# A change to a kernel

A Trainium2 kernel in Tile. Each change is traced through the code before it is run; then its result is given, and at the end why.

## The inputs

From the reference program:

~~~python
D_MODEL = 1024
BATCH = 1
SEQ = 1024
DEPTH = 2
A_HEAD_DIM = 64
A_HEADS = D_MODEL // A_HEAD_DIM
D_A = A_HEADS * A_HEAD_DIM
LORA_W = 64
LORA_A = 64
RWKV_GN_EPS = 64e-5
POOL_WINDOWS = (2, 4, 8, 16)
POOL_GROUPS = 4
D_B = 3 * D_MODEL // 4
POOL_CH = D_B // POOL_GROUPS
C_HEAD_DIM = 64
D_C = 3 * D_MODEL // 4
C_HEADS = D_C // C_HEAD_DIM
DILATION_GROUPS = ((128, 1), (512, 4), (2048, 16))
C_HEADS_PER_GROUP = C_HEADS // len(DILATION_GROUPS)
D_C_OUT = C_HEADS_PER_GROUP * C_HEAD_DIM
ROPE_THETA = 10000.0
Q_BLOCK = 128
N_SHIFT = 3 * D_A + 2 * LORA_W + 2 * LORA_A
SPLIT_SIZES = (N_SHIFT, D_A, D_B, D_B, D_C, D_C, D_C, D_C_OUT, D_MODEL, D_MODEL, D_MODEL)
N_IN = sum(SPLIT_SIZES)
DEEPNORM_ALPHA = (2 * DEPTH) ** 0.25
DEEPNORM_BETA = (8 * DEPTH) ** -0.25
LN_EPS = 1e-5
kernel_name = "hybrid_rwkv7_pool_dilated_attn_encoder"
_drawn_inputs = setup_inputs
def setup_inputs(seed: int = 0) -> dict:
    key = jax.random.key(seed)
    ks = jax.random.split(key, 24)
    f32 = jnp.float32
    L = DEPTH
    nrm = lambda kk, shape, s: jax.random.normal(kk, shape, f32) * s
    return {
        "x": nrm(ks[0], (BATCH, SEQ, D_MODEL), 1.0),
        "w_in": nrm(ks[1], (L, D_MODEL, N_IN), D_MODEL ** -0.5),
        "b_in": nrm(ks[2], (L, N_IN), 0.02),
        "rwkv_mu": jax.random.uniform(ks[3], (L, 2, N_SHIFT), f32, 0.0, 0.5),
        "rwkv_w0": jax.random.uniform(ks[4], (L, 2, D_A), f32, -6.0, 1.0),
        "rwkv_w_up": nrm(ks[5], (L, 2, LORA_W, D_A), 0.1),
        "rwkv_a0": nrm(ks[6], (L, 2, D_A), 0.5),
        "rwkv_a_up": nrm(ks[7], (L, 2, LORA_A, D_A), 0.1),
        "rwkv_k_k": 0.85 + nrm(ks[8], (L, D_A), 0.05),
        "rwkv_k_a": 1.0 + nrm(ks[9], (L, D_A), 0.05),
        "rwkv_r_k": nrm(ks[10], (L, A_HEADS, A_HEAD_DIM), 0.1),
        "rwkv_gn_g": 1.0 + nrm(ks[11], (L, D_A), 0.05),
        "rwkv_gn_b": nrm(ks[12], (L, D_A), 0.02),
        "pool_w": nrm(ks[13], (L, POOL_GROUPS, POOL_CH, POOL_CH), POOL_CH ** -0.5),
        "pool_b": nrm(ks[14], (L, D_B), 0.02),
        "pool_scale": 1.0 + nrm(ks[15], (L, D_B), 0.05),
        "proj_a": nrm(ks[16], (L, D_A, D_MODEL), DEEPNORM_BETA * D_A ** -0.5),
        "proj_b": nrm(ks[17], (L, D_B, D_MODEL), DEEPNORM_BETA * D_B ** -0.5),
        "proj_c": nrm(ks[18], (L, D_C_OUT, D_MODEL), DEEPNORM_BETA * D_C_OUT ** -0.5),
        "w_out": nrm(ks[19], (L, D_MODEL, D_MODEL), DEEPNORM_BETA * D_MODEL ** -0.5),
        "ln_g": 1.0 + nrm(ks[20], (L, D_MODEL), 0.05),
        "ln_b": nrm(ks[21], (L, D_MODEL), 0.02),
    }
def setup_inputs(seed=0):
    import zlib
    import numpy as np
    out = dict(_drawn_inputs(seed))
    spreads = {}
    factors = {'b_in': 8.0,
     'rwkv_w_up': 8.0,
     'rwkv_a0': 3.933,
     'rwkv_a_up': 3.141,
     'rwkv_k_k': 30.3,
     'rwkv_k_a': 8.0,
     'rwkv_r_k': 2.836,
     'rwkv_gn_g': 8.0,
     'rwkv_gn_b': 34.794,
     'pool_b': 8.0,
     'pool_scale': 8.0,
     'proj_c': 7.073}
    for name, (base, spread) in spreads.items():
        noise = np.random.default_rng([zlib.crc32(name.encode()), seed]).standard_normal(out[name].shape)
        drawn = base * np.exp(spread * noise) if base else spread * noise
        out[name] = __import__('jax').numpy.asarray(drawn.astype(out[name].dtype))
    for name, factor in factors.items():
        out[name] = (out[name] * factor).astype(out[name].dtype)
    return out
~~~

## The kernel

This version passes the check below. Parts that the changes do not touch are left out, as marked.

~~~python
from contextlib import ExitStack
import numpy as np
import concourse.bass as bass
import concourse.tile as tile
from concourse import mybir
from concourse._compat import with_exitstack
F32 = mybir.dt.float32
F32R = mybir.dt.float32r
F16 = mybir.dt.float16
AF = mybir.ActivationFunctionType
ALU = mybir.AluOpType
AX = mybir.AxisListType
PSUM = bass.MemoryType.PSUM
DRAM = bass.MemoryType.DRAM
DEPTH, S, D = 2, 1024, 1024
ZA, PB, ZB, QC, KC, VC, ZC, GA, GB, GC = 3328, 4352, 5120, 5888, 6656, 7424, 8192, 8448, 9472, 10496
CDEC = -0.5 * float(np.exp(-0.5))
ALPHA = float((2 * DEPTH) ** 0.25)
# ... lines 19 to 22 left out
for _n, _w in (("ident", 128), ("ones", 128), ("pedge", 102), ("mscf", 128), ("mscb", 128), ("scf", 256), ("scb", 256),
# ... lines 24 to 29 left out
def make_consts():
# ... lines 31 to 34 left out
    put("ident", np.eye(128, dtype=np.float32))
# ... lines 36 to 44 left out
    for nm, b in (("lvf", 0), ("lvb", 1)):
        ms = []
        for m in (1, 2, 4, 8, 16, 32):
            if b == 0:
                ms.append(((s // m) % 2 == 1) & (t // m == s // m - 1))
            else:
                ms.append(((s // m) % 2 == 0) & (t // m == s // m + 1))
# ... lines 52 to 70 left out
    j = np.arange(256)[None, :]
    for n, off in (("am0", 0), ("am1", 64), ("am2", 128)):
        put(n, np.where(np.abs(j - off - q) <= 64, 0, NEG).astype(np.float32))
    jj = np.arange(128)[None, :]
    put("am3", np.where(jj // 64 == q // 64, 0, NEG).astype(np.float32))
    inv = np.power(np.float32(10000.0), -np.arange(0, 64, 2, dtype=np.float32) / np.float32(64))
    ang = np.arange(1024, dtype=np.float32)[:, None] * inv[None, :].astype(np.float32)
    ang = np.concatenate([ang, ang], 1).T
    sg = np.where(np.arange(64) < 32, -1.0, 1.0).astype(np.float32)[:, None]
    put("cos", two(np.cos(ang)))
    put("sin", two(np.sin(ang) * sg))
# ... lines 82 to 87 stand in the diff
    def __init__(self, fn, steps, needs=(), gives=(), ring=None, chain=True, rows=0.5, side=()):
        self.fn, self.steps, self.needs, self.gives, self.ring, self.chain, self.rows = fn, steps, tuple(needs), tuple(gives), ring, chain, rows
        self.side = side
class Feed:
    def __init__(self, queues):
        self.q = [list(q) for q in queues]
        self.n = sum(t.count for q in self.q for t in q)
        self.th = []
        self.nxt = None
        self.tok = {}
    def work(self):
        return 640.0 * self.n
    def draw(self):
        live = [q for q in self.q if q]
        if not live:
            return None
        for q in live:
            if all(n in self.tok for n in q[0].needs):
# ... lines 106 to 108 left out
        return self.n
    def __getitem__(self, i):
        while len(self.th) <= i:
            if self.nxt is None:
                self.nxt = self.draw()
            self.th += self.nxt
            self.nxt = self.draw()
        return self.th[i]
class Sched:
    def __init__(self):
        self.clock = {"P": 0.0, "D": 0.0, "A": 0.0, "G": 0.0, "S": 0.0}
# ... lines 120 to 147 stand in the diff
        if feed:
            fi = len(streams)
            streams.append(feed)
# ... lines 151 to 164 stand in the diff
                    continue
                th = s[pos[i]]
                if any(n not in self.tok for n in th.needs):
                    continue
                r = rdy[i] if th.chain else 0.0
                for n in th.needs:
                    r = max(r, self.tok[n])
                e = th.steps[0][0] if th.steps else "P"
# ... lines 173 to 186 stand in the diff
                key = (max(0.0, st - now - 30.0) if st >= 0 else -1.0, i)
                if bk is None or key < bk:
                    best, bk = i, key
            if best < 0:
                raise RuntimeError("stuck: " + "; ".join(f"{s[p].fn.__qualname__} {[n for n in s[p].needs if n not in self.tok]}" for s, p in zip(streams, pos) if p < len(s)))
            th = streams[best][pos[best]]
# ... lines 193 to 199 stand in the diff
                LOG(th.fn, th.steps)
            th.fn()
            t = rdy[best] if th.chain else 0.0
            for n in th.needs:
                t = max(t, self.tok[n])
            if th.ring:
                t = max(t, self.rings[th.ring[0]][th.ring[1] - 1])
            p0 = None
            for e, ns in th.steps:
                t = max(t, ck[e])
                if e == "P" and p0 is None:
                    p0 = t
                t = self.pe(t, ns, th.rows) if e == "P" else t + ns
                ck[e] = t if e != "S" else t - 0.8 * ns
                t += HOP
            if LOG is not None:
                MODEL.append((p0, ck["P"]))
            for e, ns in th.side:
                ck[e] = max(ck[e], ck["P"]) + ns
            if th.ring:
                r = self.rings[th.ring[0]]
                for _ in range(th.ring[1]):
                    r.pop(0)
                    r.append(t)
            rdy[best] = max(rdy[best], t)
            for g in th.gives:
                self.tok[g] = t
# ... lines 227 to 231 left out
def trunk(ctx: ExitStack, tc: tile.TileContext, a: dict, out, dbg=None):
    nc = tc.nc
    dbg = dbg or {}
    gp = ctx.enter_context(tc.tile_pool(name="glob", bufs=1))
    wp = ctx.enter_context(tc.tile_pool(name="wts", bufs=2))
    pp = ctx.enter_context(tc.tile_pool(name="par", bufs=1))
    psd = ctx.enter_context(tc.tile_pool(name="psd", bufs=2, space=PSUM))
    psm = ctx.enter_context(tc.tile_pool(name="psm", bufs=2, space=PSUM))
    pst = ctx.enter_context(tc.tile_pool(name="pst", bufs=2, space=PSUM))
    pss = ctx.enter_context(tc.tile_pool(name="pss", bufs=1, space=PSUM))
    dr = ctx.enter_context(tc.tile_pool(name="scr", bufs=1, space=DRAM))
    tt = nc.vector.tensor_tensor
    stt = nc.vector.scalar_tensor_tensor
# ... lines 245 to 249 left out
        return cst[:, o:o + w]
    ident, ones = C("ident"), C("ones")
    eps = gp.tile([128, 4], F32, name="eps")
    nc.vector.memset(eps[:, 0:1], 1e-12)
    nc.vector.memset(eps[:, 1:2], 64e-5)
    nc.vector.memset(eps[:, 2:3], 1e-5)
    nc.vector.memset(eps[:, 3:4], 1.0)
    xh = gp.tile([128, 8, 1024], F32R, name="xh")
    xl = gp.tile([128, 8, 1024], F32R, name="xl")
    oa = dr.tile([1024, 1024], F32, name="oa")
# ... lines 260 to 282 stand in the diff
                 ("gnb", 8), ("pb", 6), ("psc", 6), ("lng", 8), ("lnb", 8)):
        PB_[n] = (_o, r)
        _o += r
    for n, r in (("bh", 90), ("c0", 26), ("w0h", 16), ("a0h", 16), ("ka5", 8), ("ka1", 8), ("gng4", 8), ("gnb4", 8), ("ps4", 6), ("pbs", 6)):
        PB_[n] = (_o, r)
        _o += r
    NCOL = _o
    pc = {}
    def load_params(l):
        t = pp.tile([128, NCOL], F32, tag="pc", name="pc")
        groups = [["b"], ["mu0", "mu1", "w0", "a0", "kk", "ka", "rk", "gng", "gnb"], ["pb", "psc", "lng", "lnb"]]
        rv = lambda ap: ap.rearrange("(r p) -> r p", p=128)
        zv = lambda ap: ap.rearrange("z (r p) -> (z r) p", p=128)
        src = {"b": rv(a["b_in"][l]), "mu0": rv(a["rwkv_mu"][l, 0]), "mu1": rv(a["rwkv_mu"][l, 1]),
# ... lines 297 to 299 left out
               "lng": rv(a["ln_g"][l]), "lnb": rv(a["ln_b"][l])}
        for g in groups:
            st = pp.tile([128, 128], F32, tag="pst", name="pst_")
            r0 = 0
            base = PB_[g[0]][0]
            for n in g:
                r = PB_[n][1]
                nc.sync.dma_start(out=st[r0:r0 + r, :], in_=src[n])
                r0 += r
            ps = psm.tile([128, 128], F32, tag="m", name="psp")
            nc.tensor.transpose(ps[:, 0:r0], st[0:r0, :], ident[0:r0, 0:r0])
            nc.vector.tensor_copy(t[:, base:base + r0], ps[:, 0:r0])
        def P(n, i=0, w=1):
            o, r = PB_[n]
            return t[:, o + i:o + i + w]
# ... lines 315 to 321 left out
        tt(out=all_("c0"), in0=all_("mu0"), in1=all_("mu1"), op=ALU.add)
        ts(out=all_("c0"), in0=all_("c0"), scalar1=-1.0, scalar2=1.0, op0=ALU.mult, op1=ALU.add)
        ts(out=all_("ka1"), in0=all_("ka"), scalar1=-0.5, scalar2=1.0, op0=ALU.mult, op1=ALU.add)
        tt(out=all_("pbs"), in0=all_("pb"), in1=all_("ps4"), op=ALU.mult)
        pc["P"] = P
    def xr(k, h):
        return xh[:, k, h * 512:(h + 1) * 512], xl[:, k, h * 512:(h + 1) * 512]
    class Dense:
# ... lines 330 to 334 left out
        def dma_to(self, i):
            while self.n_dma <= min(i, len(self.pieces) - 1):
                src, k0, n = self.pieces[self.n_dma]
                r = wp.tile([128, 4, 128], F32, tag="wr", name="wr", bufs=3)
# ... lines 339 to 344 left out
        def split_to(self, i):
            while self.n_split <= min(i, len(self.pieces) - 1):
# ... lines 347 to 349 left out
                hi = wp.tile([128, 4, 128], F32R, tag="wh", name="wh", bufs=2)
                lo = wp.tile([128, 4, 128], F32R, tag="wl", name="wl", bufs=2)
                nc.scalar.copy(hi[:, 0:n, :], r[:, 0:n, :])
                nc.gpsimd.tensor_tensor(out=lo[:, 0:n, :], in0=r[:, 0:n, :], in1=hi[:, 0:n, :], op=ALU.subtract)
                self.cur[self.n_split] = (hi, lo)
                self.n_split += 1
        def tile(self, *args, **kw):
            return self.lazy(*args, **kw).thunks()
        def lazy(self, src, nk, rhs, evac, halves=(0, 1), needs=(), **kw):
            b = Bag()
            b.needs, b.count = tuple(needs), nk * len(halves)
            b.thunks = lambda: self.make(src, nk, rhs, evac, halves, needs, **kw)
            return b
        def make(self, src, nk, rhs, evac, halves=(0, 1), needs=(), gives=(), ev=(("A", 570.0),)):
            ids = []
            for k0 in range(0, nk, 4):
                ids.append(len(self.pieces))
                self.pieces.append((src, k0, min(4, nk - k0)))
            st = {}
            out_ = []
            def mm(pi, kk, h):
                def fn():
                    if pi == 0 and kk == 0:
                        st[h] = psd.tile([128, 512], F32, tag="d", name="psdn")
                    if kk == 0 and h == halves[0]:
                        self.split_to(ids[pi])
                        self.dma_to(ids[pi] + 2)
                    if kk == 1 and h == halves[0]:
                        self.split_to(ids[pi] + 1)
                    hi, lo = self.cur[ids[pi]]
# ... lines 380 to 388 left out
            for pi in range(len(ids)):
                for h in halves:
                    for kk in range(min(4, nk - 4 * pi)):
                        last = 4 * pi + kk == nk - 1
# ... lines 393 to 398 left out
    dn = Dense()
    sc = Sched()
    def rwkv(l):
        P = pc["P"]
        w_in = a["w_in"][l]
        with ExitStack() as es:
            bp = es.enter_context(tc.tile_pool(name="rbig", bufs=1))
            rp = es.enter_context(tc.tile_pool(name="ring", bufs=2))
            dt_ = es.enter_context(tc.tile_pool(name="dtmp", bufs=1))
# ... lines 408 to 426 left out
            def raw_evac(col, key):
                def ev(h, ps):
                    if h == 0:
                        t = bp.tile([128, 1026], F32, tag="raw", name="raw", bufs=2)
                        nc.gpsimd.memset(t[:, 0:1], 0.0)
                        nc.gpsimd.memset(t[:, 1025:1026], 0.0)
                        J[key] = t
                    act(J[key][:, 1 + 512 * h:513 + 512 * h], ps, AF.Identity, bias=P("b", col))
# ... lines 435 to 460 left out
            def z_evac(j):
                col = 26 + j
                def ev(h, ps):
                    if h == 0:
                        J["sz", j] = bp.tile([128, 1024], F32, tag="sz", name="sz")
                    s = J["sz", j][:, 512 * h:512 * h + 512]
                    zb = bp.tile([128, 512], F32, tag="o1", name="zb", bufs=2)
                    act(s, ps, AF.Tanh, bias=P("bh", col), scale=0.5)
                    act(zb, ps, AF.Identity, bias=P("b", col))
                    stt(out=s, in0=s, scalar=1.0, in1=zb, op0=ALU.add, op1=ALU.mult)
                return ev
            def g_evac(j):
                col = GA // 128 + j
                def ev(h, ps):
                    t = bp.tile([128, 512], F32, tag="o1", name="gt", bufs=2)
                    act(t, ps, AF.Tanh, bias=P("bh", col), scale=0.5)
                    nc.gpsimd.dma_start(out=sga[j * 128:(j + 1) * 128, h * 512:(h + 1) * 512], in_=t)
# ... lines 478 to 481 left out
            def pair_uv(j):
                o = []
                def tr(gs, tg, par):
                    tiles = [2 * gs[0], 2 * gs[0] + 1, 2 * gs[1], 2 * gs[1] + 1]
                    def fn():
                        v = J["vt", j]
                        if par == 0:
                            J["uvps"] = ps = psm.tile([128, 4, 128], F32, tag="m", name="psv")
                            for i in range(4):
                                nc.tensor.transpose(ps[:, i, :], v[:, tiles[i] * 128:(tiles[i] + 1) * 128], ident)
                            for q in gs:
                                J["uv", j, q] = rp.tile([128, 4, 128], F32, tag=tg, name="uv", bufs=2)
                        ps = J["uvps"]
                        for qq in range(2):
                            nc.scalar.copy(J["uv", j, gs[qq]][64:128, par::2, :], ps[64 * par:64 * par + 64, 2 * qq:2 * qq + 2, :])
# ... lines 497 to 504 left out
            def pair_kk(j):
# ... lines 506 to 509 left out
                def f4(h):
                    def fn():
                        ps = psm.tile([128, 512], F32, tag="m", name="psk")
                        s = J["sq"][:, h * 512:(h + 1) * 512]
                        nc.tensor.matmul(ps, lhsT=ones, rhs=s, start=True, stop=True)
                        act(s, ps, AF.Ln, bias=eps[:, 0:1])
# ... lines 516 to 530 left out
                mr = mixes(("r", j), j, once(("rt", j), lambda: bp.tile([128, 1024], F32, tag="r", name="r")),
# ... lines 532 to 535 left out
            def pair_bonus(j):
# ... lines 537 to 541 left out
                def f2(h):
                    def fn():
                        ps = psm.tile([128, 512], F32, tag="m", name="psb")
                        sl = slice(h * 512, (h + 1) * 512)
                        nc.tensor.matmul(ps, lhsT=ones, rhs=J["rkk"][:, sl], start=True, stop=True)
                        stt(out=J["bv", j][:, sl], in0=ps, scalar=0.25, in1=J["vt", j][:, sl], op0=ALU.mult, op1=ALU.mult)
# ... lines 548 to 550 left out
            def prep(j, d, q):
# ... lines 552 to 554 left out
                Q = 4 * j + q
# ... lines 556 to 607 left out
                    def fn():
                        if h == 0:
                            J["sc", d, q % 2] = rp.tile([128, 4, 2, 128], F32, tag=f"sc{d}", name="sc")
                        sc = J["sc", d, q % 2]
                        ar, nk = J["ar", d, q % 2], J["nk", d, q % 2]
                        ps = psm.tile([128, 4, 128], F32, tag="m", name="pssc")
                        hs = slice(64 * h, 64 * h + 64)
                        for c in range(4):
                            nc.tensor.matmul(ps[:, c, :], lhsT=nk[hs, c].rearrange("p a t -> p (a t)"),
                                             rhs=ar[hs, c].rearrange("p a t -> p (a t)"), start=True, stop=True)
                        tt(out=sc[:, :, h, :], in0=ps, in1=bcm(msc[d], 4), op=ALU.mult)
# ... lines 619 to 651 left out
                    def fn():
                        ps = pst.tile([128, 4, 64], F32, tag="t", name="pst2")
                        mm8(ps, L["nh"], L["T"])
                        tt(out=L["X"], in0=ps, in1=bcm(lv[d][i], 4), op=ALU.mult)
# ... lines 656 to 660 left out
                    def fn():
                        if i < 5:
                            ps = pst.tile([128, 2, 4, 64], F32, tag="t", name="pst3")
                            mm8(ps[:, 0], L["U"], L["X"])
                            mm8(ps[:, 1], L["X"], L["U"])
                            p0, p1 = half(ps[:, 0], m, d), half(ps[:, 1], m, 1 - d)
                            t0, t1 = half(L["T"], m, d), half(L["U"], m, 1 - d)
                            tt(out=t0, in0=p0, in1=t0, op=ALU.add)
                            tt(out=t1, in0=p1, in1=t1, op=ALU.add)
                        else:
                            ps = pst.tile([128, 4, 64], F32, tag="t", name="pst3")
                            mm8(ps, L["U"], L["X"])
                            hs = slice(32 * d, 32 * d + 32)
                            tt(out=L["T"][:, :, hs], in0=ps[:, :, hs], in1=L["T"][:, :, hs], op=ALU.add)
# ... lines 675 to 707 left out
            def seq(j, d, q):
                o = []
                Q = 4 * j + q
# ... lines 711 to 722 left out
                            nc.tensor.matmul(p[0:64, 64 * h:64 * h + 64], lhsT=J["sc", d, b][64:128, c, h, 0:64],
                                             rhs=J["uv", j, gq][64:128, c, 64 * h:64 * h + 64], start=False, stop=True,
                                             skip_group_check=True)
# ... lines 726 to 730 left out
                            nc.tensor.matmul(p[0:64, 128 + 64 * h:192 + 64 * h], lhsT=J["sc", d, b][0:64, c, h, 0:64],
                                             rhs=st["rs"][:, 64 * h:64 * h + 64], start=False, stop=True, skip_group_check=True)
# ... lines 733 to 741 left out
                            nc.tensor.matmul(p[64:128, 64 * h:64 * h + 64], lhsT=J["sc", d, b][:, c, h, 64:128],
                                             rhs=J["uv", j, gq][:, c, 64 * h:64 * h + 64], start=False, stop=True, skip_group_check=True)
# ... lines 744 to 788 left out
                    def fn():
                        ps = psm.tile([128, 4, 128], F32, tag="m", name="psy")
                        for i in range(4):
                            nc.tensor.transpose(ps[:, i, :], J["y", j][:, 4 * g + i, :], ident)
                        o1 = bp.tile([128, 512], F32, tag="o1", name="o1", bufs=2)
                        sl = slice(512 * g, 512 * g + 512)
                        act(o1, ps.rearrange("p a b -> p (a b)"), AF.Identity, bias=P("gnb4", j), scale=P("gng4", j))
                        tt(out=o1, in0=o1, in1=J["bv", j][:, sl], op=ALU.add)
                        tt(out=o1, in0=o1, in1=J["sz", j][:, sl], op=ALU.mult)
                        nc.gpsimd.dma_start(out=oa[j * 128:(j + 1) * 128, sl], in_=o1)
# ... lines 799 to 831 left out
            for j in range(NJ):
                for q in range(4):
                    for d in range(2):
                        x_, y_, z_ = prep(j, d, q)
# ... lines 836 to 839 left out
            feed = Feed([dense, gates])
# ... lines 841 to 843 left out
        act(dst, ps, AF.Tanh, bias=pc["P"]("bh", col), scale=0.5)
        act(zb, ps, AF.Identity, bias=pc["P"]("b", col))
        stt(out=dst, in0=dst, scalar=1.0, in1=zb, op0=ALU.add, op1=ALU.mult)
    def attention(l, och, ocl):
        P = pc["P"]
        w_in = a["w_in"][l]
        with ExitStack() as es:
# ... lines 851 to 870 left out
            def qkv_evac(n, ct, col, dil):
                def ev(h, ps):
                    if h == 0:
                        J[n, ct] = a2.tile([128, 1024], F32, tag="raw" + n, name="raw" + n)
                    dst = J[n, ct].rearrange("p (r i) -> p i r", r=dil)[:, h * (512 // dil):(h + 1) * (512 // dil), :]
                    act(dst, ps.rearrange("p (i r) -> p i r", r=dil), AF.Identity, bias=P("b", col))
# ... lines 877 to 897 left out
            def vtrans(ct, slot, dil, prev):
                offs = VO if dil == 1 else list(range(0, 1024, 128))
                o = []
                for g0 in range(0, len(offs), 4):
                    def fn(g0=g0):
                        n = min(4, len(offs) - g0)
                        ps = psm.tile([128, 4, 128], F32, tag="m", name="psv")
                        for i in range(n):
                            nc.tensor.transpose(ps[:, i, :], J["v", ct][:, offs[g0 + i]:offs[g0 + i] + 128], ident)
                        nc.scalar.copy(vts[slot][:, g0:g0 + n, :, 0:64], ps[:, 0:n, :].rearrange("p n (h c) -> p n h c", h=2))
                    o.append(Th(fn, [("P", 428.0), ("A", 478.0)], needs=([("raw", "v", ct)] + prev) if g0 == 0 else (), ring=("m", 1),
                                gives=[("vt", ct)] if g0 + 4 >= len(offs) else ()))
# ... lines 910 to 927 left out
            def unit(ct, slot, h, u, spec, first, last):
# ... lines 929 to 932 left out
                hs = slice(64 * h, 64 * h + 64)
# ... lines 934 to 1010 left out
            dense, ro, vt, un, cb = [], [], [], [[], []], []
            for n, ct in enumerate(order):
                dil = DIL[ct // 2]
                prev = [("att", order[n - 2], h) for h in range(2)] if n >= 2 else []
                for nm, base in (("q", QC), ("k", KC), ("v", VC)):
                    col = base // 128 + ct
                    nd = prev if nm != "v" else ([("vt", order[n - 2])] if n >= 2 else [])
                    dense += dn.tile(w_in[:, col * 128:(col + 1) * 128], 8, xr, qkv_evac(nm, ct, col, dil), needs=nd, gives=[("raw", nm, ct)])
# ... lines 1019 to 1024 left out
            for i in range(2):
                col = ZC // 128 + i
                dense += dn.tile(w_in[:, col * 128:(col + 1) * 128], 8, xr, szc_evac(i), gives=[("szc", i)], ev=(("A", 1140.0), ("D", 600.0)))
            cbs = [combine(t) for t in range(8)]
            sc.run([ro, vt, un[0], un[1], cbs[0] + cbs[2] + cbs[4] + cbs[6], cbs[1] + cbs[3] + cbs[5] + cbs[7], dense])
    def pool(l, obh, obl):
        P = pc["P"]
        w_in = a["w_in"][l]
        with ExitStack() as es:
            bp = es.enter_context(tc.tile_pool(name="pbig", bufs=1))
            b2 = es.enter_context(tc.tile_pool(name="pring", bufs=2))
            edge = C("pedge").rearrange("p (i e) -> p i e", e=17)
            J = {}
            def p_evac(i):
                def ev(h, ps):
                    if h == 0:
                        J["p", i] = t = b2.tile([128, 1041], F32, tag="pt", name="pt")
                        nc.gpsimd.memset(t[:, 0:9], 0.0)
                        nc.gpsimd.memset(t[:, 1033:1041], 0.0)
                    act(J["p", i][:, 9 + 512 * h:521 + 512 * h], ps, AF.Identity, bias=P("b", PB // 128 + i))
                return ev
            def mixed(i):
                H = i // 3
                def f1():
                    t = b2.tile([128, 1041], F32, tag="cs", name="cs", bufs=1)
                    J["cs"] = t
                    nc.vector.tensor_tensor_scan(out=t, data0=eps[:, 3:4].to_broadcast([128, 1041]), data1=J["p", i], initial=0.0,
                                                 op0=ALU.mult, op1=ALU.add)
                def f2():
                    cs = J["cs"]
                    J["w"] = w = b2.tile([128, 1024], F32, tag="w", name="w", bufs=1)
                    parts = [(slice(0, 128), POOL_HALF[i * 128 // 192])] if i % 3 != 1 else \
                        [(slice(0, 64), POOL_HALF[2 * H]), (slice(64, 128), POOL_HALF[2 * H + 1])]
                    for s, hf in parts:
                        tt(out=w[s], in0=cs[s, 9 + hf:1033 + hf], in1=cs[s, 8 - hf:1032 - hf], op=ALU.subtract)
                    tt(out=w[:, 0:8], in0=w[:, 0:8], in1=edge[:, i, 0:8], op=ALU.mult)
                    tt(out=w[:, 1016:1024], in0=w[:, 1016:1024], in1=edge[:, i, 8:16], op=ALU.mult)
                def f3():
                    w = J["w"]
                    stt(out=w, in0=w, scalar=edge[:, i, 16:17], in1=J["p", i][:, 9:1033], op0=ALU.mult, op1=ALU.subtract)
                    if i % 3 == 0:
                        J["mh"] = bp.tile([128, 3, 1024], F32R, tag="mh", name="mh")
                        J["ml"] = bp.tile([128, 3, 1024], F32R, tag="ml", name="ml")
                    mh, ml = J["mh"][:, i % 3, :], J["ml"][:, i % 3, :]
                    nc.scalar.copy(mh, w)
                    tt(out=ml, in0=w, in1=mh, op=ALU.subtract)
                return [Th(f1, [("D", 1100.0)], needs=[("praw", i)] + ([("y", 2)] if i == 3 else [])), Th(f2, [("D", 1300.0 if i % 3 != 1 else 2400.0)]),
                        Th(f3, [("D", 1080.0), ("A", 950.0), ("D", 1080.0)], gives=[("mix", i)])]
            def wsrc(H, ot):
                w0, w1 = a["pool_w"][l, 2 * H], a["pool_w"][l, 2 * H + 1]
                def fill(r):
                    if ot == 0:
# ... lines 1077 to 1079 left out
                    elif ot == 1:
# ... lines 1081 to 1090 left out
            def z_evac(i):
                def ev(h, ps):
                    if h == 0:
                        J["sz", i] = b2.tile([128, 1024], F32, tag="sz", name="sz")
                    silu2(ps, ZB // 128 + i, J["sz", i][:, 512 * h:512 * h + 512], b2, "zb")
                return ev
            def y_evac(i):
                def ev(h, ps):
                    hs = slice(512 * h, 512 * h + 512)
                    y = b2.tile([128, 512], F32, tag="y", name="y")
                    act(y, ps, AF.Identity, scale=P("ps4", i), bias=P("pbs", i))
                    tt(out=y, in0=y, in1=J["sz", i][:, hs], op=ALU.mult)
                    nc.scalar.copy(obh[:, i, hs], y)
                    tt(out=obl[:, i, hs], in0=y, in1=obh[:, i, hs], op=ALU.subtract)
                return ev
            def mr(ot):
                ks = ((0, 1), (0, 1, 2), (1, 2))[ot]
                return lambda k, h: (J["mh"][:, ks[k], h * 512:(h + 1) * 512], J["ml"][:, ks[k], h * 512:(h + 1) * 512])
            dense, ew = [], []
            for H in range(2):
                for i in range(3 * H, 3 * H + 3):
                    nd = [("mix", i - 2)] if i >= 2 else []
                    dense += dn.tile(w_in[:, PB + i * 128:PB + (i + 1) * 128], 8, xr, p_evac(i), needs=nd, gives=[("praw", i)])
                    ew += mixed(i)
                for i in range(3 * H, 3 * H + 3):
                    dense += dn.tile(w_in[:, ZB + i * 128:ZB + (i + 1) * 128], 8, xr, z_evac(i), gives=[("zb", i)], ev=(("A", 1140.0), ("D", 600.0)))
                    nk = (2, 3, 2)[i % 3]
                    dense += dn.tile(wsrc(H, i % 3), nk, mr(i % 3), y_evac(i), needs=[("mix", 3 * H + 2)], gives=[("y", i)],
                                     ev=(("A", 500.0), ("D", 600.0), ("A", 500.0), ("D", 600.0)))
            sc.run([ew, dense])
    def proj_bc(l, obh, obl, och, ocl):
        with ExitStack() as es:
            b2 = es.enter_context(tc.tile_pool(name="qring", bufs=2))
            J = {}
            def rh(hi, lo):
                return lambda k, h: (hi[:, k, h * 512:(h + 1) * 512], lo[:, k, h * 512:(h + 1) * 512])
            def gate(br, d, h):
                g = b2.tile([128, 512], F32, tag="g", name="g", bufs=4)
                nc.sync.dma_start(out=g, in_=sga[br * 1024 + d * 128:br * 1024 + (d + 1) * 128, h * 512:(h + 1) * 512])
                return g
            def ev_b(d):
                def ev(h, ps):
                    J["m", h] = m = b2.tile([128, 512], F32, tag="m", name="m", bufs=4)
                    stt(out=m, in0=J["gb", d, h], scalar=1.0, in1=ps, op0=ALU.add, op1=ALU.mult)
                return ev
            def ev_c(d):
                def ev(h, ps):
# ... lines 1138 to 1145 stand in the diff
                def pre(d=d):
                    for h in range(2):
                        J["gb", d, h] = gate(1, d, h)
                        J["gc", d, h] = gate(2, d, h)
# ... lines 1150 to 1267 stand in the diff
        sc.tok.clear()
        rwkv(l)
        if "oa" in dbg:
            nc.sync.dma_start(out=dbg["oa"], in_=oa)
            return
        with tc.tile_pool(name="ocp", bufs=1) as op:
            och = op.tile([128, 2, 1024], F32R, name="och")
            ocl = op.tile([128, 2, 1024], F32R, name="ocl")
            attention(l, och, ocl)
            with tc.tile_pool(name="obp", bufs=1) as obp:
                obh = obp.tile([128, 6, 1024], F32R, name="obh")
                obl = obp.tile([128, 6, 1024], F32R, name="obl")
                pool(l, obh, obl)
                proj_bc(l, obh, obl, och, ocl)
        merge(l)
def kernel(**inputs):
# ... lines 1284 to 1291 left out
    out = nc.dram_tensor("out_0_dram", (1, S, D), F32, kind="ExternalOutput").ap()
# ... lines 1293 to 1299 left out
~~~

## The check

Each version is built for the chip and then run in the instruction-level simulator with its race detector on. The run must end, and the outputs must be finite and agree with the reference within bounds. A version can fail by a data race, a semaphore race, a deadlock, NaN or inf, wrong values, a read of memory that it has not written, or a refusal by the build. The simulator fills memory that was never written with NaN and refuses most reads of bytes that still belong to an earlier tile. Tile gives a tile its slot at its first write; tiles of one tag take their slots in the order in which the code first writes them, while other ready work may be reordered; a deadlock over slots is found when the kernel is built.

## Change 1, to the kernel above

~~~diff
--- before.py
+++ after.py
@@ -82,6 +82,8 @@
     return c
 HOP = 200.0
 TICK, NEED = 3413.0, 3060.0
+WIN, MARG, LOWM, COLDOK = 2400.0, 1.2, 1.0, 3060.0
+SLACK, RESERVE, LATE, BACK = 3000.0, 20000.0, 0.0, 900.0
 LOG = None
 class Th:
     __slots__ = ("fn", "steps", "needs", "gives", "ring", "chain", "rows", "side")
@@ -120,28 +122,26 @@
         self.tok = {}
         self.rings = {"m": [0.0, 0.0], "t": [0.0, 0.0], "d": [0.0, 0.0]}
         self.warm = False
-        self.tick = 0.0
-        self.cols = 0.0
-    def to(self, t):
-        while t >= self.tick + TICK:
-            self.warm = self.cols >= NEED
-            self.cols = 0.0
-            self.tick += TICK
+        self.hist = []
     def pe(self, start, ns, rows):
-        self.to(start)
-        t = start
-        left = ns
-        while left > 0:
-            self.to(t)
-            f = 1.0 if self.warm else 2.0
-            step = min(left * f, self.tick + TICK - t)
-            if step <= 0:
-                step = 1.0
-            self.cols += step / f * 2.4 * rows
-            t += step
-            left -= step / f
-        return t
-    def run(self, streams, feed=None, slack=3000.0, reserve=40000.0):
+        if not self.warm and self.cols(start - 2 * TICK, start) > 2 * COLDOK:
+            self.warm = True
+        elif self.warm and start > 4 * TICK and self.cols(start - TICK, start) < NEED * LOWM:
+            self.warm = False
+        f = 1.0 if self.warm else 2.0
+        self.hist.append((start, start + ns * f, 2.4 * rows / f))
+        if len(self.hist) > 400:
+            del self.hist[:300]
+        return start + ns * f
+    def cols(self, a, b):
+        s = 0.0
+        for x, y, r in reversed(self.hist):
+            if y <= a:
+                break
+            s += r * max(0.0, min(y, b) - max(x, a))
+        return s
+    def run(self, streams, feed=None, slack=None, reserve=None):
+        slack, reserve = slack or SLACK, reserve or RESERVE
         pe = lambda th: sum(ns for e, ns in th.steps if e == "P")
         streams = list(streams)
         fi = -1
@@ -151,14 +151,13 @@
             feed.tok = self.tok
         ftot = max(1.0, feed.work() - reserve) if feed else 1.0
         otot = max(1.0, sum(pe(t) for s in streams if s is not feed for t in s))
-        fdone = odone = 0.0
+        fdone = odone = lead = 0.0
         pos = [0] * len(streams)
         rdy = [0.0] * len(streams)
         left = sum(len(s) for s in streams)
         ck = self.clock
         while left:
             now = ck["P"]
-            self.to(now)
             best, bk = -1, None
             for i, s in enumerate(streams):
                 if pos[i] >= len(s):
@@ -173,14 +172,11 @@
                 if th.ring:
                     r = max(r, self.rings[th.ring[0]][th.ring[1] - 1])
                 if e == "P":
-                    st = max(now, r)
+                    st = max(now, r + LATE)
                 else:
-                    st = max(now, r - 300.0, ck[e] - 900.0)
+                    st = max(now, r - 300.0, ck[e] - BACK)
                 if i == fi:
-                    room = self.tick + TICK - now
-                    want = NEED * 1.12 - self.cols
-                    lead = fdone - ftot * odone / otot
-                    if want > room * 2.4 * (0.33 if self.warm else 0.0) and lead < 6 * slack:
+                    if st <= now + 50.0 and (not self.warm or self.cols(now - WIN, now) < NEED * WIN / TICK * MARG):
                         st = -1.0
                     elif lead > slack:
                         st = max(st, now + 0.25 * (lead - slack) + 400.0)
@@ -193,7 +189,9 @@
             pos[best] += 1
             if best == fi:
                 fdone += pe(th)
+                lead = min(lead + pe(th), 3 * slack)
             else:
+                lead -= pe(th) * max(0.0, ftot - fdone) / max(1.0, otot - odone)
                 odone += pe(th)
             left -= 1
             if LOG is not None:
@@ -260,23 +258,19 @@
     sga = dr.tile([3072, 1024], F32, name="sga")
     mbc = dr.tile([1024, 1024], F32, name="mbc")
     att = dr.tile([1024, 3, 4, 66], F32, name="att")
-    xf = dr.tile([1024, 1024], F32, name="xf")
+    xt = dr.tile([1024, 1024], F32, name="xt")
     def load_x():
         with tc.tile_pool(name="xin", bufs=2) as xp:
             for t in range(8):
-                xt = xp.tile([128, 1024], F32, tag="xt", name="xt")
-                nc.sync.dma_start(out=xt, in_=a["x"][0, t * 128:(t + 1) * 128, :])
+                xi = xp.tile([128, 1024], F32, tag="xi", name="xi")
+                nc.sync.dma_start(out=xi, in_=a["x"][0, t * 128:(t + 1) * 128, :])
                 for g in range(2):
                     ps = psm.tile([128, 4, 128], F32, tag="m", name="psx")
                     for k in range(4):
-                        nc.tensor.transpose(ps[:, k, :], xt[:, (4 * g + k) * 128:(4 * g + k + 1) * 128], ident)
+                        nc.tensor.transpose(ps[:, k, :], xi[:, (4 * g + k) * 128:(4 * g + k + 1) * 128], ident)
                     hi = xh[:, 4 * g:4 * g + 4, t * 128:(t + 1) * 128]
                     nc.scalar.copy(hi, ps)
                     tt(out=xl[:, 4 * g:4 * g + 4, t * 128:(t + 1) * 128], in0=ps, in1=hi, op=ALU.subtract)
-            for k in range(8):
-                xt = xp.tile([128, 1024], F32, tag="xt", name="xt")
-                nc.gpsimd.tensor_tensor(out=xt, in0=xh[:, k, :], in1=xl[:, k, :], op=ALU.add)
-                nc.gpsimd.dma_start(out=xf[k * 128:(k + 1) * 128, :], in_=xt)
     PB_ = {}
     _o = 0
     for n, r in (("b", 90), ("mu0", 26), ("mu1", 26), ("w0", 16), ("a0", 16), ("kk", 8), ("ka", 8), ("rk", 8), ("gng", 8),
@@ -1138,8 +1132,8 @@
                     m = J["m", h]
                     t = b2.tile([128, 512], F32, tag="t", name="t")
                     stt(out=t, in0=J["gc", d, h], scalar=1.0, in1=ps, op0=ALU.add, op1=ALU.mult)
-                    nc.gpsimd.tensor_tensor(out=m, in0=m, in1=t, op=ALU.add)
-                    nc.gpsimd.dma_start(out=mbc[d * 128:(d + 1) * 128, h * 512:(h + 1) * 512], in_=m)
+                    tt(out=m, in0=m, in1=t, op=ALU.add)
+                    nc.sync.dma_start(out=mbc[d * 128:(d + 1) * 128, h * 512:(h + 1) * 512], in_=m)
                 return ev
             dense = []
             for d in range(8):
@@ -1150,118 +1144,118 @@
                 dense += [Th(pre, [], chain=False)]
                 cs = slice(d * 128, (d + 1) * 128)
                 dense += dn.tile(a["proj_b"][l][:, cs], 6, rh(obh, obl), ev_b(d), ev=(("D", 600.0),))
-                dense += dn.tile(a["proj_c"][l][:, cs], 2, rh(och, ocl), ev_c(d), ev=(("D", 600.0),))
+                dense += dn.tile(a["proj_c"][l][:, cs], 2, rh(och, ocl), ev_c(d), ev=(("D", 1200.0),))
             load = []
             for k in range(8):
                 def fn(k=k):
                     t = b2.tile([128, 1024], F32, tag="oa", name="oat")
                     nc.sync.dma_start(out=t, in_=oa[k * 128:(k + 1) * 128, :])
                     nc.scalar.copy(xh[:, k, :], t)
-                    nc.gpsimd.tensor_tensor(out=xl[:, k, :], in0=t, in1=xh[:, k, :], op=ALU.subtract)
-                load += [Th(fn, [("S", 3000.0), ("A", 950.0), ("G", 2400.0)])]
+                    tt(out=xl[:, k, :], in0=t, in1=xh[:, k, :], op=ALU.subtract)
+                load += [Th(fn, [("S", 3000.0), ("A", 950.0), ("D", 1140.0)])]
             sc.run([load, dense])
     def merge(l):
-        P = pc["P"]
         last = l == DEPTH - 1
         with ExitStack() as es:
             bp = es.enter_context(tc.tile_pool(name="mbig", bufs=1))
             b2 = es.enter_context(tc.tile_pool(name="mring", bufs=2))
-            mh = bp.tile([128, 8, 1024], F32R, name="mh")
-            ml = bp.tile([128, 8, 1024], F32R, name="ml")
-            s = [bp.tile([128, 8, 512], F32, name=f"s{h}") for h in range(2)]
-            on = bp.tile([128, 128], F32, name="on")
-            nc.vector.memset(on, 1.0 / 1024)
+            mh = bp.tile([128, 8, 512], F32R, name="mh")
+            ml = bp.tile([128, 8, 512], F32R, name="ml")
+            wh = bp.tile([128, 8, 1024], F32R, name="woh")
+            wl = bp.tile([128, 8, 1024], F32R, name="wol")
+            gb = bp.tile([128, 2, 1024], F32, name="gb")
+            nc.sync.dma_start(out=gb[:, 0, :], in_=a["ln_g"][l].partition_broadcast(128))
+            nc.sync.dma_start(out=gb[:, 1, :], in_=a["ln_b"][l].partition_broadcast(128))
+            xres = a["x"][0] if l == 0 else xt
             J = {}
             def ld(src, d, h, tag):
-                t = b2.tile([128, 512], F32, tag="g" if tag == "g" else "b", name=tag, bufs=4)
+                t = b2.tile([128, 512], F32, tag=tag, name=tag)
                 nc.sync.dma_start(out=t, in_=src[d * 128:(d + 1) * 128, h * 512:(h + 1) * 512])
                 J[tag, d, h] = t
             def ev_a(d):
                 def ev(h, ps):
-                    hs = slice(512 * h, 512 * h + 512)
                     m = J["g", d, h]
                     stt(out=m, in0=m, scalar=1.0, in1=ps, op0=ALU.add, op1=ALU.mult)
                     tt(out=m, in0=m, in1=J["b", d, h], op=ALU.add)
-                    nc.scalar.copy(mh[:, d, hs], m)
-                    nc.gpsimd.tensor_tensor(out=ml[:, d, hs], in0=m, in1=mh[:, d, hs], op=ALU.subtract)
+                    nc.scalar.copy(mh[:, d, :], m)
+                    tt(out=ml[:, d, :], in0=m, in1=mh[:, d, :], op=ALU.subtract)
                 return ev
-            def ev_o(e):
-                def ev(h, ps):
-                    stt(out=s[h][:, e, :], in0=J["x", e, h], scalar=ALPHA, in1=ps, op0=ALU.mult, op1=ALU.add)
-                    if e == 1:
-                        J["acc", h] = c = b2.tile([128, 512], F32, tag="acc", name="acc")
-                        nc.gpsimd.tensor_tensor(out=c, in0=s[h][:, 0, :], in1=s[h][:, 1, :], op=ALU.add)
-                    elif e > 1:
-                        nc.gpsimd.tensor_tensor(out=J["acc", h], in0=J["acc", h], in1=s[h][:, e, :], op=ALU.add)
-                return ev
-            def mr(k, h):
-                return mh[:, k, h * 512:(h + 1) * 512], ml[:, k, h * 512:(h + 1) * 512]
-            def norm(h):
+            def wo(k):
+                def fn():
+                    t = b2.tile([128, 1024], F32, tag="s", name="wor", bufs=3)
+                    nc.sync.dma_start(out=t, in_=a["w_out"][l][k * 128:(k + 1) * 128, :])
+                    nc.scalar.copy(wh[:, k, :], t)
+                    tt(out=wl[:, k, :], in0=t, in1=wh[:, k, :], op=ALU.subtract)
+                return fn
+            def token(t):
                 L = {}
                 o = []
-                def mean():
-                    L["m"] = ps = psm.tile([128, 512], F32, tag="m", name="psmean")
-                    nc.tensor.matmul(ps, lhsT=on, rhs=J["acc", h], start=True, stop=True)
-                def centre(e):
+                ts_ = slice(128 * (t % 4), 128 * (t % 4) + 128)
+                def mm(k, n):
                     def fn():
-                        tt(out=s[h][:, e, :], in0=s[h][:, e, :], in1=L["m"], op=ALU.subtract)
-                        q = b2.tile([128, 512], F32, tag="q", name="q")
-                        act(q, s[h][:, e, :], AF.Square)
-                        if e == 0:
-                            L["q0"] = q
-                        elif e == 1:
-                            nc.gpsimd.tensor_tensor(out=J["acc", h], in0=L["q0"], in1=q, op=ALU.add)
-                        else:
-                            nc.gpsimd.tensor_tensor(out=J["acc", h], in0=J["acc", h], in1=q, op=ALU.add)
+                        if k == 0:
+                            L[n] = psd.tile([128, 512], F32, tag="d", name="pso")
+                        if k == 0 and n == 0:
+                            L["s"] = b2.tile([128, 1024], F32, tag="s", name="s", bufs=3)
+                            nc.sync.dma_start(out=L["s"], in_=xres[128 * t:128 * t + 128, :])
+                        ps, ns = L[n], slice(512 * n, 512 * n + 512)
+                        nc.tensor.matmul(ps, lhsT=mh[:, k, ts_], rhs=wh[:, k, ns], start=(k == 0), stop=False)
+                        nc.tensor.matmul(ps, lhsT=mh[:, k, ts_], rhs=wl[:, k, ns], start=False, stop=False)
+                        nc.tensor.matmul(ps, lhsT=ml[:, k, ts_], rhs=wh[:, k, ns], start=False, stop=(k == 7))
+                        if k == 7:
+                            s = L["s"]
+                            stt(out=s[:, ns], in0=s[:, ns], scalar=ALPHA, in1=ps, op0=ALU.mult, op1=ALU.add)
+                            if n == 0:
+                                L["st"] = b2.tile([128, 2, 6], F32, tag="st", name="st")
+                            nc.vector.bn_stats(out=L["st"][:, n, :], in_=s[:, ns])
                     return fn
-                def var():
-                    ps = psm.tile([128, 512], F32, tag="m", name="psvar")
-                    nc.tensor.matmul(ps, lhsT=on, rhs=J["acc", h], start=True, stop=True)
-                    L["v"] = v = b2.tile([128, 512], F32, tag="v", name="v", bufs=1)
-                    L["r"] = r = b2.tile([128, 512], F32, tag="r", name="r", bufs=1)
-                    nc.vector.tensor_scalar(out=v, in0=ps, scalar1=1e-5, scalar2=None, op0=ALU.add)
-                    act(r, v, AF.Ln)
-                    act(r, r, AF.Exp, scale=-0.5)
-                    tt(out=v, in0=v, in1=r, op=ALU.mult)
-                    stt(out=v, in0=v, scalar=-0.5, in1=r, op0=ALU.mult, op1=ALU.mult)
-                    stt(out=r, in0=v, scalar=1.5, in1=r, op0=ALU.add, op1=ALU.mult)
-                def out1(e):
+                def stat():
+                    L["v"] = v = b2.tile([128, 5], F32, tag="v", name="v")
+                    nc.vector.bn_aggr(out=v[:, 0:2], in_=L["st"].rearrange("p n c -> p (n c)"))
+                    nc.vector.tensor_scalar(out=v[:, 1:2], in0=v[:, 1:2], scalar1=1e-5, scalar2=None, op0=ALU.add)
+                    act(v[:, 2:3], v[:, 1:2], AF.Ln)
+                    act(v[:, 2:3], v[:, 2:3], AF.Exp, scale=-0.5)
+                    tt(out=v[:, 3:4], in0=v[:, 1:2], in1=v[:, 2:3], op=ALU.mult)
+                    stt(out=v[:, 3:4], in0=v[:, 3:4], scalar=-0.5, in1=v[:, 2:3], op0=ALU.mult, op1=ALU.mult)
+                    stt(out=v[:, 4:5], in0=v[:, 3:4], scalar=1.5, in1=v[:, 2:3], op0=ALU.add, op1=ALU.mult)
+                def norm():
+                    s, v = L["s"], L["v"]
+                    nc.vector.tensor_scalar(out=s, in0=s, scalar1=v[:, 0:1], scalar2=v[:, 4:5], op0=ALU.subtract, op1=ALU.mult)
+                    for n in range(2):
+                        ns = slice(512 * n, 512 * n + 512)
+                        tt(out=s[:, ns], in0=s[:, ns], in1=gb[:, 0, ns], op=ALU.mult)
+                        nc.gpsimd.tensor_tensor(out=s[:, ns], in0=s[:, ns], in1=gb[:, 1, ns], op=ALU.add)
+                    nc.sync.dma_start(out=out[0, 128 * t:128 * t + 128, :] if last else xt[128 * t:128 * t + 128, :], in_=s)
+                def back(g):
                     def fn():
-                        se = s[h][:, e, :]
-                        hs = slice(512 * h, 512 * h + 512)
-                        tt(out=se, in0=se, in1=L["r"], op=ALU.mult)
-                        act(se, se, AF.Identity, scale=P("lng", e), bias=P("lnb", e))
-                        if not last:
-                            nc.scalar.copy(xh[:, e, hs], se)
-                            tt(out=xl[:, e, hs], in0=se, in1=xh[:, e, hs], op=ALU.subtract)
-                            nc.gpsimd.dma_start(out=xf[e * 128:(e + 1) * 128, hs], in_=se)
+                        ps = psm.tile([128, 4, 128], F32, tag="m", name="psx")
+                        for k in range(4):
+                            nc.tensor.transpose(ps[:, k, :], L["s"][:, (4 * g + k) * 128:(4 * g + k + 1) * 128], ident)
+                        hi = xh[:, 4 * g:4 * g + 4, t * 128:(t + 1) * 128]
+                        nc.scalar.copy(hi, ps)
+                        tt(out=xl[:, 4 * g:4 * g + 4, t * 128:(t + 1) * 128], in0=ps, in1=hi, op=ALU.subtract)
                     return fn
-                def out2(i, g):
-                    def fn():
-                        ps = psm.tile([128, 4, 128], F32, tag="m", name="pso")
-                        for k in range(4):
-                            nc.tensor.transpose(ps[:, k, :], s[h][:, 4 * g + k, 128 * i:128 * i + 128], ident)
-                        t = b2.tile([128, 512], F32, tag="q", name="ot")
-                        nc.scalar.copy(t, ps.rearrange("p k c -> p (k c)"))
-                        nc.sync.dma_start(out=out[0, 512 * h + 128 * i:512 * h + 128 * i + 128, 512 * g:512 * g + 512], in_=t)
-                    return fn
-                o.append(Th(mean, [("P", 860.0)], needs=[("s", h)], ring=("m", 1)))
-                o += [Th(centre(e), [("D", 600.0), ("A", 500.0), ("G", 1200.0)], chain=False) for e in range(8)]
-                o.append(Th(var, [("P", 860.0), ("D", 350.0), ("A", 1000.0), ("D", 1200.0)], ring=("m", 1)))
-                o += [Th(out1(e), [("D", 600.0), ("A", 500.0), ("A", 500.0), ("D", 600.0)], chain=False) for e in range(8)]
-                if last:
-                    o += [Th(out2(i, g), [("P", 428.0), ("A", 500.0)], ring=("m", 1)) for g in range(2) for i in range(4)]
-                return o
-            dense = []
-            for d in range(8):
-                dense += [Th(lambda d=d: [ld(sga, d, h, "g") for h in range(2)] + [ld(mbc, d, h, "b") for h in range(2)], [], chain=False)]
-                dense += dn.tile(a["proj_a"][l][:, d * 128:(d + 1) * 128], 8, xr, ev_a(d), ev=(("D", 1200.0), ("A", 500.0), ("G", 1200.0)))
+                d = []
+                for n in range(2):
+                    for k in range(8):
+                        d.append(Th(mm(k, n), [("P", 640.0)] + ([("D", 1200.0)] if k == 7 else []), rows=1.0, chain=False,
+                                    needs=[("wo", k)] if t == 0 else (), gives=[("tok", t)] if k == 7 and n == 1 else ()))
+                o.append(Th(stat, [("D", 200.0), ("A", 2900.0), ("D", 200.0)], needs=[("tok", t)]))
+                o.append(Th(norm, [("D", 1900.0), ("G", 1225.0)]))
+                if not last:
+                    o += [Th(back(g), [("P", 428.0), ("A", 480.0), ("D", 602.0)], ring=("m", 1), needs=[("tok", 4 * (t // 4) + 3)] if g == 0 else ()) for g in range(2)]
+                return d, o
+            dense, ln = [], []
             for h in range(2):
-                for e in range(8):
-                    dense += [Th(lambda e=e, h=h: ld(xf, e, h, "x"), [], chain=False)]
-                    dense += dn.tile(a["w_out"][l][:, e * 128:(e + 1) * 128], 8, mr, ev_o(e), halves=(h,), gives=[("s", h)] if e == 7 else (),
-                                     ev=(("D", 600.0), ("G", 1200.0)))
-            sc.run([norm(0) + norm(1), dense])
+                for d in range(8):
+                    dense += [Th(lambda d=d, h=h: (ld(sga, d, h, "g"), ld(mbc, d, h, "b")), [], chain=False)]
+                    dense += dn.tile(a["proj_a"][l][:, d * 128:(d + 1) * 128], 8, xr, ev_a(d), halves=(h,), ev=(("D", 1200.0), ("A", 500.0), ("D", 600.0)))
+                for t in range(4 * h, 4 * h + 4):
+                    x_, y_ = token(t)
+                    dense += x_
+                    ln += y_
+            wos = [Th(wo(k), [("S", 3000.0), ("A", 950.0), ("D", 1140.0)], gives=[("wo", k)], chain=False) for k in range(8)]
+            sc.run([ln, wos, dense])
     load_x()
     for l in range(dbg.get("layers", DEPTH)):
         load_params(l)
~~~

### Trace

1. Hunks in order.
   - Constants WIN, MARG, LOWM, COLDOK, SLACK, RESERVE, LATE and BACK are added.
   - `Sched`: `tick`, the number `cols` and `to()` go; `hist`, a method `cols(a, b)`, a new `pe` and new `lead` arithmetic come. No memory is touched, only the order of thunks.
   - DRAM `xf` becomes `xt`. `load_x` renames its SBUF tag to "xi" and drops the `xf` store.
   - `proj_bc`: two GpSimd ops move to `tt`, and the `mbc` store moves to `nc.sync`.
   - `merge` is rewritten. `mh`/`ml` are [128,8,512], `wh`/`wl` are [128,8,1024] and `gb` is [128,2,1024]. Tags are "g", "b", "st" and "v" with 2 buffers and "s" with 3. PSUM tags are "d" and "m". Output is token-major.

2. Sched. Is any old attribute still used? In the printed lines `self.to(now)` and `want = NEED * 1.12 - self.cols` are both removed, and `self.cols(...)` is called only as a method. `lead` is set in `fdone = odone = lead = 0.0` before use. Without a feed, `fi = -1`, so the feed branch is never entered, and `max(1.0, otot - odone)` keeps the divisor nonzero. Readiness is still tested by `if any(n not in self.tok for n in th.needs)`, so needs stay respected under any new order. The rwkv order will shift. Tile derives its dependencies from whatever order is emitted. The rwkv needs and its `sc.run` call are left out, so that part stays a residual risk.

3. load_x. Does anything still read `xf`? The only reader, `ld(xf, e, h, "x")`, is deleted. The new source is `xres = a["x"][0] if l == 0 else xt`. For l=0 this is an input. For l=1, `xt` rows 128t to 128t+127 were stored by `norm` for t=0..7 of layer 0, so all 1024 rows are written. This closes on the `nc.sync.dma_start(out=out... if last else xt...)` line.

4. proj_bc. `tt(out=m, in0=m, in1=t)` has SBUF operands starting at partition 0, which is legal on VectorE. The `mbc` store keeps its F32 dtype, so a HWDGE queue may carry it. Nothing fails here.

5. Space of merge, per partition.
   - Old: mh+ml 64 KiB, s 32, on 0.5, g+b 16, acc 4, q 4, v+r 4, in all 124.5 KiB.
   - New: mh+ml 32, wh+wl 64, gb 8, s 3×4=12, g+b 2×2×2=8, in all 124 KiB, plus st 2×48 B and v 2×20 B, which is 126976+136=127112 B against 127488 B. It is smaller, so no overflow arises even if the small tiles are padded to 32 B.

6. proj_a by halves. For h=0, d=0..7, `ev_a` fills `mh[:, d, :]` with 512 columns. Tokens 0..3 read `ts_` = 0:128 up to 384:512. For h=1, `ev_a` overwrites the same `mh`. Could token 3 then read new data? `dense` is one stream (proj_a h=0, tokens 0..3, proj_a h=1, tokens 4..7), so the overwrite is emitted after token 3's reads and Tile orders it as a WAR. In `make`, halves=(1,) still splits and loads, since `h == halves[0]` holds, and `st[1]` is allocated at pi=0, kk=0. `J["g", d, h]` is loaded by the thunk just before its tile, and two buffers suffice because each is consumed before the next but one.

7. Output matmul. `lhsT=mh[:, k, ts_]` is [128 features, 128 tokens] and `rhs=wh[:, k, ns]` is [128, 512]. The product is token × output column, summed over k=0..7, which is m.T @ w_out. Start is only at k=0 of the first product and stop at the third product of k=7. One [128,512] F32 tile is exactly one bank. The Trainium skill (PSUM page) says that the first matmul clears the bits of its bank and the later ones accumulate; n=0 and n=1 use separate "d" tiles, so neither clears the other. `wh[:, k, :]` is written by `wo(k)`, and token 0 needs ("wo", k), so the emitted write precedes the first read; later tokens follow it in `dense`.

8. Layer norm. `bn_stats` sees 512 values per half into st[:, n, :], and `bn_aggr` over 12 values gives mean and variance in v[:, 0:2]. Then v1 = var+1e-5 and v2 = exp(-0.5 ln v1). Next v3 = -0.5·v1·v2², and v4 = (v3+1.5)·v2, the Newton step for 1/sqrt. `norm` gives (s-mean)·v4, then times `gb[:, 0]`, plus `gb[:, 1]`. Both rows are broadcast loads over 128 partitions, with index along the free dimension matching the token-major layout. The values agree with the old form. The GpSimd add touches SBUF only.

9. Back to xh. Token t, group g transposes columns (4g+k)·128 of `s` and writes xh[:, 4g:4g+4, 128t:128t+128]. For t=0..3 these are columns 0..511, while proj_a for h=1 reads 512..1023. The h=0 readers were emitted before any token. Group g=0 at t=4 waits for ("tok", 7), and all h=1 readers come earlier. There is no clobber.

10. Slots of tag "s". Is there a cycle? Token 0 holds s0 until `back(0)` and `back(1)`, and `back(0)` needs ("tok", 3), given by the last matmul thunk of token 3. That stream first writes s3, a fourth live tile over 3 slots. The stream `ln` is serial, so stat(1) and norm(1) are also emitted after token 0's back. In code order, s3's DMA therefore precedes the transposes that release s0.
   - The ("tok", 3) need is only an emission order; it creates no instruction dependency. s0's release depends on norm(0), its store and eight transposes into "m".
   - Those read s0, `ident` and a free "m" slot (two slots, two groups). None reads s3 or token 3's PSUM.
   - Tile lets other ready work go ahead, so the transposes can be placed while s3's DMA waits for its slot. Token 3's matmuls need "d" only; its stt waits for s3, the next proj_a tile waits for "d", and the transposes are still ready on PE.

11. Tag "st" has the same shape: st3 waits for stat(1), which reads only st1 and is ready once token 1's stats exist; v1 takes the second "v" slot. Then s4 waits for s1, whose release needs norm(1) and psx tiles; these need "m" slots freed by token 0's copies into xh columns 0:128, whose readers are earlier. For h=1, s7 waits for s4 in the same way. No dependency closes a ring.

12. The raw weight tiles "wor" share tag "s". Each is released by its copy and subtraction, which depend on nothing in token 0. In layer 1 there is no `back`, so s0 is released by its store. No cycle here.

13. Weighing. Values, space, operand legality and DRAM coverage close. The riskiest access is the first write of s3 in layer 0, emitted while s0, s1 and s2 are live. It closes because `nc.tensor.transpose(ps[:, k, :], L["s"]...)` of token 0 depends on nothing of token 3 and may be placed first. Left over are the new rwkv emission order and the strength of that reordering, both of which would show as a slot deadlock. The forecast is a pass.

Verdict before the run: it passes the check (chance of passing: 73 in 100).

### Result

The version deadlocked.

~~~text
DeadlockException: Deadlock detected!
Tile s_30240 (needed by I-30241, InstDMACopy from kernel.py::1200) is waiting for a slot of tag 's' (without tag= or offset=, a tile's tag is its name) of pool 'mring' (bufs=3); all of that tag's slots are held by s_30055, s_30112, s_30183.
Tile psdn_30300 (needed by I-30303, InstMatmult from kernel.py::377) is waiting for a slot of tag 'd' of pool 'psd' (bufs=2); all of that tag's slots are held by pso_30239, pso_30269.
If the tiles on a line above must be live at the same time, raise bufs= for their tag or give some of them another tag.
  line 1287, in kernel: with tile.TileContext(nc) as tc:
~~~

## Trying a fix

Step 10 counted the four tiles but trusted the transposes to go ahead. Ids 30055, 30112 and 30183 hold tag "s" for tokens 0 to 2; s_30240 belongs to token 3, whose two "d" tiles are pso_30239 and pso_30269. Those wait for an stt that reads s_30240, so psdn_30300, likely the first proj_a tile of h=1, waits too. Token 0 frees "s" only by `back`, which the added need ("tok", 4 * (t // 4) + 3) puts behind token 3's matmuls, and evidently behind the blocked one. The freeing transposes must be emitted before the fourth "s" tile. That need protects nothing: the xh columns' proj_a readers already precede the tokens. A fourth buffer costs 4 KiB in tight space. Tag "st" has the same slip: tile t needs stat(t-2) emitted first.

~~~diff
--- before.py
+++ after.py
@@ -1240,9 +1240,11 @@
                     for k in range(8):
                         d.append(Th(mm(k, n), [("P", 640.0)] + ([("D", 1200.0)] if k == 7 else []), rows=1.0, chain=False,
-                                    needs=[("wo", k)] if t == 0 else (), gives=[("tok", t)] if k == 7 and n == 1 else ()))
-                o.append(Th(stat, [("D", 200.0), ("A", 2900.0), ("D", 200.0)], needs=[("tok", t)]))
-                o.append(Th(norm, [("D", 1900.0), ("G", 1225.0)]))
+                                    needs=([("wo", k)] if t == 0 else []) + ([("sfree", t - 3)] if t >= 3 and k == 0 and n == 0 else [])
+                                    + ([("stfree", t - 2)] if t >= 2 and k == 7 and n == 0 else []),
+                                    gives=[("tok", t)] if k == 7 and n == 1 else ()))
+                o.append(Th(stat, [("D", 200.0), ("A", 2900.0), ("D", 200.0)], needs=[("tok", t)], gives=[("stfree", t)]))
+                o.append(Th(norm, [("D", 1900.0), ("G", 1225.0)], gives=[("sfree", t)] if last else ()))
                 if not last:
-                    o += [Th(back(g), [("P", 428.0), ("A", 480.0), ("D", 602.0)], ring=("m", 1), needs=[("tok", 4 * (t // 4) + 3)] if g == 0 else ()) for g in range(2)]
+                    o += [Th(back(g), [("P", 428.0), ("A", 480.0), ("D", 602.0)], ring=("m", 1), gives=[("sfree", t)] if g == 1 else ()) for g in range(2)]
                 return d, o
             dense, ln = [], []
~~~

Each token from 3 on now starts only after token t-3's last use of its "s" tile is emitted, and "st" is guarded alike. The new needs point only to earlier tokens, so `Sched` cannot get stuck. No space is added. Token t writes xh columns whose proj_a readers were emitted before it, so values hold. Left are the left-out rwkv order and a fault in layer 1 that this deadlock hid. A pass is likely. Chance of passing: 84 in 100.

The patched version passed the check.

The pass bears out the emission-order cause, but TensorE's order is still inferred, and the patched version was not run on a chip. "frees "s" only by `back`" is too narrow: `norm`'s store reads the tile too. The patch cures the fault for the check. The `sfree` and `stfree` needs add order that no run tested alone or showed to be needed, and give up `dense` running ahead of `ln` there.

## Why change 1 failed

The rule that decides the case comes from the code and the message: four tiles must be live in three slots before the first release, and what would release one is emitted too late. Before the change, `merge` kept `s` as one tile per half, allocated once from a pool with `bufs=1`. The ring slots that the `w_out` matmuls and their loads reused were not held by the thunks of `norm`, so all of those matmuls could be emitted before `norm` read `s`.

On a chip. The build stops while the instructions are being ordered, so no program exists and nothing reaches a chip.

The trace in hindsight. Step 10 found the fourth live tile, then dismissed it: the need "is only an emission order; it creates no instruction dependency", and the transposes "can be placed while s3's DMA waits". That assumed that TensorE work may pass the blocked `proj_a` matmul, which likely stands ahead of it. The step itself noted that this tile "waits for "d"", without asking what stands behind it.

Step 11 repeats the error. `stat(1)` is chained behind token 0's backs, so it too is emitted after token 3's `bn_stats`, which needs a slot of tag "st" that only `stat(1)` can free. The message does not report this; the patched version orders it by `stfree`. Step 13 ranked the right access as riskiest and closed it on the same assumption. The byte totals of step 5 recount correctly.

To carry over. When a need or the order of a stream delays the last reader of a ring tile until a later loop trip, count the first writes of that tag emitted from that tile's own up to that reader. If more than `bufs` of the tiles so counted must be live at the same time and the engines' order is fixed to that of emission, treat it as a deadlock unless the releasing instructions precede, on their own engine, everything that waits for the slot, directly or through another tile.
